# A change to a kernel

A Trainium2 kernel in Tile. Each change is traced through the code before it is run; then its result is given, and at the end why.

## The inputs

From the reference program:

~~~python
D_MODEL = 1024
BATCH = 1
SEQ = 512
DEPTH = 2
HEAD_DIM = 64
D_FF = 2816
ROPE_THETA = 10000.0
NORM_EPS = 1e-6
NEG_INF = -1e30
A_HEADS = 4
A_VDIM = 2 * HEAD_DIM
A_OUT = A_HEADS * A_VDIM
A_QBLOCK = 128
A_SIZES = (2 * A_HEADS * HEAD_DIM, 2 * A_HEADS * HEAD_DIM, A_OUT)
A_COLS = sum(A_SIZES)
B_HEADS = 8
B_DIM = B_HEADS * HEAD_DIM
B_W_RANK = 64
B_A_RANK = 64
B_G_RANK = 128
B_GN_EPS = 64e-5
B_SIZES = (B_DIM, B_DIM, B_DIM, B_W_RANK, B_A_RANK, B_G_RANK)
B_COLS = sum(B_SIZES)
AB_COLS = A_COLS + B_COLS
C_HEADS = 8
C_KV_GROUPS = 2
C_HPG = C_HEADS // C_KV_GROUPS
C_OUT = C_HEADS * HEAD_DIM
C_KVW = C_KV_GROUPS * HEAD_DIM
CMP_BLOCK = 32
CMP_STRIDE = 16
CMP_HIDDEN = 256
SLC_BLOCK = 64
N_SELECT = 16
WINDOW = 512
C_QBLOCK = 64
FORCE_BONUS = 1e4
C_SIZES = (C_OUT, C_KVW, C_KVW, C_KVW, C_KVW, C_KVW, C_KVW, 3 * C_HEADS)
C_COLS = sum(C_SIZES)
D_HEADS = 4
D_QK = 64
D_V = 128
D_OUT = D_HEADS * D_V
D_CHUNK = 64
D_CONV = 4
D_COLS = sum(D_SIZES)
~~~

The reference program's inputs, by name, type and shape:

~~~text
x: float32 [1, 512, 1024]
ffa_norm: float32 [2, 1024]
ffa_gate: float32 [2, 1024, 2816]
ffa_up: float32 [2, 1024, 2816]
ffa_down: float32 [2, 2816, 1024]
mix_norm: float32 [2, 1024]
ffb_norm: float32 [2, 1024]
ffb_gate: float32 [2, 1024, 2816]
ffb_up: float32 [2, 1024, 2816]
ffb_down: float32 [2, 2816, 1024]
ab_w_in: float32 [1, 1024, 3328]
ab_w_out: float32 [1, 1024, 1024]
diff_lam: float32 [1, 4, 64]
diff_subln: float32 [1, 128]
rwkv_mu: float32 [1, 1792]
rwkv_w0: float32 [1, 512]
rwkv_w2: float32 [1, 64, 512]
rwkv_a0: float32 [1, 512]
rwkv_a2: float32 [1, 64, 512]
rwkv_g2: float32 [1, 128, 512]
rwkv_kk: float32 [1, 512]
rwkv_ka: float32 [1, 512]
rwkv_rk: float32 [1, 8, 64]
rwkv_lnw: float32 [1, 512]
rwkv_lnb: float32 [1, 512]
cd_w_in: float32 [1, 1024, 2848]
cd_w_out: float32 [1, 1024, 1024]
nsa_pe_k: float32 [1, 32, 64]
nsa_w1_k: float32 [1, 2048, 256]
nsa_w2_k: float32 [1, 256, 64]
nsa_pe_v: float32 [1, 32, 64]
nsa_w1_v: float32 [1, 2048, 256]
nsa_w2_v: float32 [1, 256, 64]
mlstm_conv_w: float32 [1, 4, 512]
mlstm_conv_b: float32 [1, 512]
mlstm_ig_b: float32 [1, 4]
mlstm_fg_b: float32 [1, 4]
mlstm_norm: float32 [1, 512]
final_norm: float32 [1024]
~~~

## The kernel

This version passes the check below. Parts that the changes do not touch are left out, as marked.

~~~python
import math
from contextlib import ExitStack, contextmanager
import numpy as np
import concourse.bass as bass
import concourse.tile as tile
from concourse import mybir
F32 = mybir.dt.float32
FR = mybir.dt.float32r
BF = mybir.dt.bfloat16
AF = mybir.ActivationFunctionType
ALU = mybir.AluOpType
AX = mybir.AxisListType
P = 128
T = 512
NT = T // P
D = 1024
KD = D // P
DFF = 2816
NF = DFF // P
HF = NF // 2
EPS = 1e-6
NEG = -1e30
LC = 64
NCH = T // LC
EH = math.exp(-0.5)
N_CMP = 31
LEVELS = (2, 4, 8, 16, 32)
def _rope(pos):
    inv = (10000.0 ** (-np.arange(0, 64, 2, dtype=np.float32) / 64)).astype(np.float32)
    ang = np.asarray(pos, np.float32)[:, None] * inv[None, :]
    ang = np.concatenate([ang, ang], axis=-1).astype(np.float32)
    sgn = np.concatenate([-np.ones(32, np.float32), np.ones(32, np.float32)])
    cos, sin = np.cos(ang).T, np.sin(ang).T
    return np.tile(cos, (2, 1)), np.tile(sin, (2, 1)), np.tile(sin * sgn[:, None], (2, 1))
def _pack(parts):
    cols, at = [], {}
    n = 0
    for name, a in parts:
        a = np.asarray(a, np.float32).reshape(P, -1)
        at[name] = (n, a.shape[1])
        n += a.shape[1]
        cols.append(a)
    return np.ascontiguousarray(np.concatenate(cols, axis=1)), at
def _constants():
    p = np.arange(P)
    c128 = np.arange(P)
    s, t = (p % LC)[:, None], np.arange(LC)[None, :]
    main = [
        ("ident", np.eye(P)),
        ("ones", np.ones((P, P))),
        ("causal", np.where(c128[None, :] <= p[:, None], 0.0, NEG)),
        ("causal_t", np.where(p[:, None] <= c128[None, :], 0.0, NEG)),
    ]
    cos, sin, sins = _rope(np.arange(T))
    rope = [("cos", cos), ("sin", sins)]
    rwkv = [
        ("blk", (p[:, None] // LC == c128[None, :] // LC)),
        ("score", np.concatenate([s < t, s <= t], axis=1)),
        ("lower", s > t),
        ("x1", (t % 2 == 1) & (s == t - 1)),
        ("y1", (s % 2 == 1) & (t == s - 1)),
        ("eye2", s == t),
        ("lev", np.stack([(t // b % 2 == 1) & (s // b == t // b - 1) for b in LEVELS], axis=1)),
        ("reset", np.tile((np.arange(T) % LC != 0), (P, 1))),
    ]
    end = 16 * np.arange(N_CMP) + 31
    ccos, csin, _ = _rope(end)
    tok = np.arange(NT)[None, :, None] * P + p[:, None, None]
    valid = np.zeros((P, NT, 32), bool)
    valid[:, :, :N_CMP] = end[None, None, :] <= tok
    nsa = [
        ("ccos", np.concatenate([ccos, np.zeros((P, 1))], axis=1)),
        ("csin", np.concatenate([csin, np.zeros((P, 1))], axis=1)),
        ("cadd", np.where(valid, 0.0, NEG)),
        ("cmul", valid),
        ("sel", np.where(p[:, None] == np.arange(4 * P)[None, :] // P, 1.0, 0.0)),
    ]
    return {"main": _pack(main), "rope": _pack(rope), "rwkv": _pack(rwkv), "nsa": _pack(nsa)}
CONST = _constants()
HALF = (slice(0, 64), slice(64, 128))
LAM0 = 0.8 - 0.6 * math.exp(-0.3 * 0)
H64 = lambda ap: ap.rearrange("p (c t) -> p c t", t=LC)
BUFS = {
    "raw": 3, "wsp": 3, "tmp": 3, "xi": NT, "g": 2, "u": 2, "hhi": HF, "hlo": HF,
    "rkv": 4, "wag": 2, "tr": 6, "tg": 2, "pc": 2, "AR": 2, "Sr0": 2, "Sr1": 2, "X": 3, "Y": 2, "w1": 2, "S": 3, "Sq": 2,
    "bonus": 1, "qk": 2, "sm_m": 4, "sm_e": 2, "smT": 1, "z": 2, "ss": 2, "junk": 1,
    "mqk": 4, "mvt": 2, "og": 4, "mw": 4, "mz": 2, "nq": 4, "nk": 2, "nv": 2, "ce": 2, "cst": 2, "cet": 2, "non": 4, "nz": 2,
    "tn": 2, "junk1": 2, "oc": 2, "om": 2, "oa": 1, "ob": 1,
}
BANKS0 = {"mm": 2, "pi": 2, "pc": 1, "py": 1, "s": 2}
BANKS1 = {"mm": 2, "s": 2, "t": 2, "ov": 1, "ms": 1}
AHEAD = {"inv": 500, "chain": 1000}
ORDER0 = [("in", 0), ("prep", 0), ("in", 1), ("inv", 0), ("din", 0), ("chain", 0), ("in", 2), ("inv", 1), ("attn", 0),
          ("chain", 1), ("din", 1), ("in", 3), ("inv", 2), ("attn", 1), ("chain", 2), ("out", 0),
          ("inv", 3), ("din", 2), ("attn", 2), ("chain", 3), ("out", 1), ("din", 3), ("attn", 3), ("out", 2), ("out", 3)]
class Trunk:
    def __init__(self, ctx, tc, a):
        self.tc, self.nc, self.a = tc, tc.nc, a
        nc = self.nc
        pool = lambda name, bufs, **kw: ctx.enter_context(tc.tile_pool(name=name, bufs=bufs, **kw))
# ... lines 101 to 103 left out
        self.raw = pool("raw", BUFS["raw"])
# ... lines 105 to 110 left out
        main, at = self.load_const(self.cp, "main")
        self.ident, self.ones = main["ident"], main["ones"]
        self.eps = self.cp.tile([P, 1], F32, name="eps")
        nc.vector.memset(self.eps, EPS)
        self.identb = self.cp.tile([P, P], BF, name="identb")
        nc.vector.tensor_copy(self.identb, self.ident)
        self.causal = self.cp.tile([P, P], BF, name="causal")
        nc.vector.tensor_copy(self.causal, main["causal"])
        self.causal_t = main["causal_t"]
    @contextmanager
    def phase(self, name, **banks):
        with self.tc.tile_pool(name=name, bufs=1, reuse_waits="tile") as pool, \
                self.tc.tile_pool(name=name + "_ps", bufs=1, space=bass.MemoryType.PSUM, reuse_waits="tile") as ps:
            self.pool, self.ps, self.banks = pool, ps, banks
            yield pool
    def psum(self, tag="mm"):
        return self.ps.tile([P, T], F32, name="ps", tag="ps_" + tag, bufs=self.banks[tag])
    def temp(self):
        return self.tmp.tile([P, T], F32, name="t", tag="t")
    def tile(self, name, shape=(P, T), dt=F32):
        return self.pool.tile(list(shape), dt, name=name, bufs=BUFS.get(name, 1))
    def log_exp_table(self):
        self.tc.keep_in_program_order(self.nc.scalar.preload_act_table_set("natural_log_exp_and_others"))
    def load_const(self, pool, name):
        arr, at = CONST[name]
        t = pool.tile([P, arr.shape[1]], F32, name=f"c_{name}")
        self.nc.sync.dma_start(t, self.a[f"c_{name}"])
        return {k: t[:, o:o + n] for k, (o, n) in at.items()}, at
    def load_vectors(self):
        nc, a = self.nc, self.a
        rows = [
            ("ffa", a["ffa_norm"].rearrange("l (r p) -> (l r) p", p=P), 16),
            ("mix", a["mix_norm"].rearrange("l (r p) -> (l r) p", p=P), 16),
# ... lines 144 to 147 left out
            ("a0", a["rwkv_a0"][0].rearrange("(r p) -> r p", p=P), 4),
            ("kk", a["rwkv_kk"][0].rearrange("(r p) -> r p", p=P), 4),
            ("ka", a["rwkv_ka"][0].rearrange("(r p) -> r p", p=P), 4),
            ("rk", a["rwkv_rk"][0].rearrange("(r h) p -> r (h p)", h=2), 4),
# ... lines 152 to 167 left out
        self.vecs = self.cp.tile([P, total], F32, name="vecs")
        nc.vector.tensor_copy(self.vecs, p[:, :total])
    def vec(self, name, i):
        c = self.vat[name] + i
        return self.vecs[:, c:c + 1]
    def mm3(self, out, w, x, start, stop):
        mm = self.nc.tensor.matmul
        mm(out, w[0], x[0], start=start, stop=False)
        mm(out, w[0], x[1], start=False, stop=False)
        mm(out, w[1], x[0], start=False, stop=stop)
    def weights(self, srcs, shape):
# ... lines 179 to 181 left out
        raw = self.raw.tile([P, D], F32, name="wraw")
# ... lines 183 to 186 left out
        hi = self.wsp.tile([P, D], FR, name="whi")
        lo = self.wsp.tile([P, D], FR, name="wlo")
# ... lines 189 to 191 left out
    def column_weights(self, w, *cols):
        if len(cols) == 1 and isinstance(cols[0], int):
            cols = ((0, cols[0], P),)
        return self.weights([(o, w[:, c:c + n].rearrange("(k p) c -> p k c", p=P)) for o, c, n in cols], (KD, P))
    def split_x(self, src, k, scale=None):
        nc = self.nc
        hi = self.xwp.tile([P, T], FR, name="xhi", tag="xhi")
        lo = self.xwp.tile([P, T], FR, name="xlo", tag="xlo")
        if scale is None:
            nc.scalar.activation(hi, src, AF.Copy)
            nc.vector.tensor_sub(lo, src, hi.bitcast(F32))
        else:
            nc.scalar.activation(hi, src, AF.Copy, scale=scale)
            nc.vector.scalar_tensor_tensor(lo, src, scale, hi.bitcast(F32), op0=ALU.mult, op1=ALU.subtract)
        return hi, lo
    def set_x(self, k, xt, norm=None):
# ... lines 208 to 217 left out
        if k == KD - 1 and norm is not None:
# ... lines 219 to 222 left out
            self.rstd = self.cp.tile([P, T], F32, name="rstd")
            nc.vector.reciprocal(self.rstd, s)
    def load_x(self, norm):
        nc = self.nc
        with self.phase("start", mm=8):
            self.load_vectors()
            xs = []
            for t in range(NT):
                xi = self.tile("xi", (P, D))
                nc.sync.dma_start(xi, self.a["x"][0, t * P:(t + 1) * P, :])
                xs.append(xi)
            for k in range(KD):
# ... lines 235 to 237 left out
                xt = self.xp.tile([P, T], F32, name="x")
                nc.vector.tensor_copy(xt, p)
                self.set_x(k, xt, norm)
    def ffn(self, wg, wu, wd, norm):
        nc = self.nc
        with self.phase("ffn", mm=8):
            for half in range(2):
                hs = []
                for i in range(HF):
                    ft = half * HF + i
                    ws = [self.column_weights(w, ft * P) for w in (wg, wu)]
                    pg, pu = self.psum(), self.psum()
                    cut = KD - 1 if ft == 0 else KD
                    for k0, k1 in ((0, cut), (cut, KD)):
                        for p, w in zip((pg, pu), ws):
                            for k in range(k0, k1):
                                self.mm3(p, (w[0][:, k], w[1][:, k]), self.xw[k], k == 0, k == KD - 1)
                    g = self.tile("g")
                    nc.vector.tensor_mul(g, pg, self.rstd)
                    nc.scalar.activation(g, g, AF.Silu)
                    u = self.tile("u")
                    nc.vector.tensor_mul(u, pu, self.rstd)
                    nc.vector.tensor_mul(u, u, g)
                    hi, lo = self.tile("hhi", dt=FR), self.tile("hlo", dt=FR)
                    nc.scalar.activation(hi, u, AF.Copy)
                    nc.vector.tensor_sub(lo, u, hi.bitcast(F32))
                    hs.append((hi, lo))
                for dp in range(0, KD, 2):
                    pd = [self.psum(), self.psum()]
                    for i0 in range(0, HF, 4):
                        n = min(4, HF - i0)
                        r0 = (half * HF + i0) * P
                        w = self.weights([(0, wd[r0:r0 + n * P, dp * P:dp * P + 256].rearrange(
                            "(k p) c -> p k c", p=P))], (n, 256))
                        for j, p in enumerate(pd):
                            for i in range(n):
                                self.mm3(p, (w[0][:, i, j * P:j * P + P], w[1][:, i, j * P:j * P + P]), hs[i0 + i],
                                         i0 + i == 0, i0 + i == HF - 1)
                    for j, p in enumerate(pd):
                        x = self.x[dp + j]
                        nc.vector.scalar_tensor_tensor(x, p, 0.5, x, op0=ALU.mult, op1=ALU.add)
                        if half:
                            self.set_x(dp + j, x, norm)
    def project(self, *cols):
        w = self.column_weights(self.w_in, *cols)
        p = self.psum("mm")
        for k in range(KD):
            self.mm3(p, (w[0][:, k], w[1][:, k]), self.xw[k], k == 0, k == KD - 1)
        return p
    def scaled(self, name, *cols, scale=None):
        p = self.project(*cols)
        t = self.tile(name) if name else self.temp()
        if scale is None:
            self.nc.vector.tensor_mul(t, p, self.rstd)
        else:
            self.nc.vector.scalar_tensor_tensor(t, p, scale, self.rstd, op0=ALU.mult, op1=ALU.mult)
        return t
    def out_project(self, w, rows, outs, last, norm):
        nc = self.nc
        os_, ws = [], []
        ohi = self.wsp.tile([P, D], FR, name="whi")
        olo = self.wsp.tile([P, D], FR, name="wlo")
        for i, (r, o) in enumerate(zip(rows, outs)):
            hi, lo = ohi[:, i * T:(i + 1) * T], olo[:, i * T:(i + 1) * T]
            nc.scalar.activation(hi, o, AF.Copy)
            nc.vector.tensor_sub(lo, o, hi.bitcast(F32))
            os_.append((hi, lo))
            ws.append(self.weights([(0, w[r * P:(r + 1) * P, :].rearrange("p (k c) -> p k c", k=KD))], (KD, P)))
        for d in range(KD):
            p = self.psum("mm")
            for i, (ow, w_) in enumerate(zip(os_, ws)):
                self.mm3(p, (w_[0][:, d], w_[1][:, d]), ow, i == 0, i == len(os_) - 1)
            x = self.x[d]
            nc.vector.tensor_add(x, x, p)
            if last:
                self.set_x(d, x, norm)
    def rope(self, t, out_name, temp):
        nc = self.nc
        sw = self.tile(temp) if temp else self.temp()
        for b in range(4):
            nc.sync.dma_start(sw[b * 32:b * 32 + 32, :], t[(b ^ 1) * 32:(b ^ 1) * 32 + 32, :])
        out = self.tile(out_name)
        nc.vector.tensor_mul(sw, sw, self.trig["sin"])
        nc.vector.tensor_mul(out, t, self.trig["cos"])
        nc.vector.tensor_add(out, out, sw)
        return out
    def to_tokens(self, t, out, stream, rows=P):
        nc = self.nc
        p = self.psum(stream)
        for i in range(NT):
            nc.tensor.transpose(p[:, i * rows:(i + 1) * rows], t[:rows, i * P:(i + 1) * P], self.ident[:rows, :rows])
        nc.scalar.activation(out, p[:, :NT * rows].rearrange("p (a b) -> p a b", b=rows), AF.Copy)
        return out
    def to_columns(self, toks, stream):
        p = self.psum(stream)
        for i, t in enumerate(toks):
            self.nc.tensor.transpose(p[:, i * P:(i + 1) * P], t, self.ident)
        return p
    def softmax_rows(self, q, k, i, z):
        nc = self.nc
        n = (i + 1) * P
        s = self.psum("s")
        nc.tensor.matmul(s[:, :n], q[:, i * P:n], k[:, :n], start=True, stop=False)
        nc.tensor.matmul(s[:, i * P:n], self.identb, self.causal, start=False, stop=True)
        m = self.tile("sm_m", (P, 1))
        nc.vector.tensor_reduce(m, s[:, :n], AX.X, ALU.max, negate=True)
        e = self.tile("sm_e")
        nc.scalar.activation(e[:, :n], s[:, :n], AF.Exp, bias=m, accum_out=z)
        return e
    def transpose_rows(self, e, i, stream):
        nc = self.nc
        p = self.psum(stream)
        for j in range(i + 1):
            nc.tensor.transpose(p[:, j * P:(j + 1) * P], e[:, j * P:(j + 1) * P], self.ident)
        t = self.tile("smT", (P, NT, P))
        nc.vector.tensor_copy(t[:, :i + 1, :].rearrange("p a b -> p (a b)"), p[:, :(i + 1) * P])
        return t
    def mix0(self, norm):
        a = self.a
        self.w_in, w_out = a["ab_w_in"][0], a["ab_w_out"][0]
        with self.phase("m0", **BANKS0):
            self.k0, _ = self.load_const(self.pool, "rwkv")
            self.trig, _ = self.load_const(self.pool, "rope")
            R, Dh, ob, oa = {}, {}, {}, {}
            self.diff_lambda()
            low = self.rwkv_low()
            for step, i in ORDER0:
# ... lines 365 to 369 left out
                elif step == "inv":
                    more = self.rwkv_prep(i + 1, R[i + 1], low) if i < 3 else iter(())
                    with self.tc.high_priority(AHEAD["inv"]):
                        for _ in self.rwkv_inverse(R[i]):
# ... lines 374 to 385 left out
    def shifted(self, c0, row, name):
        nc = self.nc
        p = self.project(c0)
        pr = self.tile("pr", (P, T + 1))
        nc.vector.memset(pr[:, 0:1], 0.0)
        nc.vector.tensor_mul(pr[:, 1:], p, self.rstd)
        t = self.temp()
        nc.scalar.activation(t, pr[:, :T], AF.Copy, scale=self.vec("mu", row))
        out = self.tile(name)
        nc.vector.scalar_tensor_tensor(out, pr[:, 1:], self.mu1[:, row:row + 1], t, op0=ALU.mult, op1=ALU.add)
        return out
    def rwkv_low(self):
        nc = self.nc
        self.mu1 = self.tile("mu1", (P, 14))
        m = self.vat["mu"]
        nc.vector.tensor_scalar(self.mu1, self.vecs[:, m:m + 14], -1.0, 1.0, op0=ALU.mult, op1=ALU.add)
        self.gneps = self.tile("gneps", (P, 2))
# ... lines 403 to 409 left out
    def rwkv_in(self, hp):
        return {"in": [self.shifted((3 + i) * T + hp * P, 4 * i + hp, "rkv") for i in range(3)]}
    def rwkv_prep(self, hp, R, low):
        nc = self.nc
        mm = nc.tensor.matmul
# ... lines 415 to 418 left out
        wag = R["wag"] = self.tile("wag", (P, 2, P))
# ... lines 420 to 424 left out
        sig = self.tile("tr")
# ... lines 426 to 428 left out
        av = self.tile("tr")
# ... lines 430 to 432 left out
        s = self.tile("tr")
        nc.vector.tensor_tensor_scan(s, K0["reset"], sig, 0.0, ALU.mult, ALU.add)
        end = H64(s)[:, :, LC - 1:LC]
        pc = R["pc"] = self.tile("pc", (P, NCH))
        nc.scalar.activation(pc, end.rearrange("p c o -> p (c o)"), AF.Exp, scale=-EH)
        d = self.tile("tr")
        nc.vector.tensor_sub(H64(d), H64(s), end.to_broadcast([P, NCH, LC]))
        AR = R["AR"] = self.tile("AR", (P, NCH, P))
        BK = R["BK"] = self.tile("BK", (P, NCH, P))
        e = self.tile("tr")
        nc.scalar.activation(e, d, AF.Exp, scale=-EH)
        nc.vector.tensor_mul(AR[:, :, LC:], H64(r), H64(e))
        nc.vector.tensor_sub(sig, d, sig)
        nc.scalar.activation(sig, sig, AF.Exp, scale=-EH)
        nc.scalar.activation(d, d, AF.Exp, scale=EH)
        sq = self.tile("tr")
        nc.scalar.activation(sq, k, AF.Square, scale=self.vec("kk", hp))
# ... lines 450 to 453 left out
        nc.scalar.activation(sq, sq, AF.Exp, scale=-0.5)
        nc.vector.scalar_tensor_tensor(sq, k, self.vec("kk", hp), sq, op0=ALU.mult, op1=ALU.mult)
# ... lines 456 to 467 left out
        bonus = R["bonus"] = self.tile("bonus")
        nc.vector.tensor_mul(bonus, p, v)
    def rwkv_inverse(self, R):
        nc = self.nc
        mm = nc.tensor.matmul
        K0 = self.k0
        AR, BK = R["AR"], R["BK"]
# ... lines 475 to 477 left out
        for j, h in enumerate(HALF):
            Sa.append(self.tile(f"Sa{j}", square))
            Sr.append(self.tile(f"Sr{j}", square))
# ... lines 481 to 492 left out
        A = self.tile("A", square)
        nc.vector.tensor_mul(A, H64(p), bc(K0["lower"]))
        X, Y = self.tile("X", square), self.tile("Y", square)
# ... lines 496 to 500 left out
        def products(lhs, rhs):
            p = self.psum("pi")
            for c in range(NCH):
                for h in HALF:
                    mm(p[h, c * LC:(c + 1) * LC], lhs[h, c, :], rhs[h, c, :], start=True, stop=True)
            return H64(p)
        for li, b in enumerate(LEVELS):
            yield
            p = products(A, X)
            W = self.tile("W", square)
            nc.vector.tensor_mul(W, p, bc(K0["lev"][:, li * LC:(li + 1) * LC]))
            p = products(Y, W)
            X2 = self.tile("X", square)
            nc.vector.tensor_add(X2, X, p)
            if b < LEVELS[-1]:
                p = products(W, Y)
                Y2 = self.tile("Y", square)
                nc.vector.tensor_add(Y2, Y, p)
                Y = Y2
            X = X2
        R["X"] = X
    def rwkv_chain(self, hp, R, low):
        nc = self.nc
        mm = nc.tensor.matmul
# ... lines 525 to 528 left out
        BT = self.tile("BT", (P, NCH, P))
# ... lines 530 to 534 left out
        UV = self.tile("UV", (P, NCH, P))
        vs = self.tile("tg").rearrange("p (m o t) -> p m o t", o=2, t=LC)
# ... lines 537 to 539 left out
        for w_, src in ((0, v), (1, vs.rearrange("p m o t -> p (m o t)"))):
# ... lines 541 to 552 left out
        BV = self.tile("BV")
        nc.scalar.activation(BV, p, AF.Copy)
        py = self.psum("py")
        S = S2 = None
        for c in range(NCH):
            w1 = BV[:, c * LC:(c + 1) * LC]
            if S is not None:
# ... lines 560 to 562 left out
                w2 = self.tile("w1", (P, LC))
# ... lines 564 to 570 left out
            if c < NCH - 1:
# ... lines 572 to 574 left out
                S2 = self.tile("S", (P, LC))
# ... lines 576 to 578 left out
                else:
                    sd = self.tile("Sq", (P, LC))
# ... lines 581 to 586 left out
            S = S2
        y, q = self.tile("tg"), self.tile("tg")
# ... lines 589 to 596 left out
        nc.scalar.activation(q, q, AF.Exp, scale=-0.5)
# ... lines 598 to 601 left out
        out = self.tile("ob")
        nc.vector.tensor_mul(out, p, y)
        return out
    def diff_lambda(self):
        nc, a = self.nc, self.a
        lm = self.temp()[:, :256].rearrange("p (j d) -> p j d", d=64)
        nc.sync.dma_start(lm, a["diff_lam"].rearrange("o j d -> o (j d)").to_broadcast([P, 256]).rearrange(
            "p (j d) -> p j d", d=64))
        ls = self.tile("ls", (P, 2))
# ... lines 611 to 613 left out
        self.nlam = self.tile("nlam", (P, 1))
        nc.vector.tensor_sub(self.nlam, ls[:, 1:2], ls[:, 0:1])
        nc.vector.tensor_scalar(self.nlam, self.nlam, -LAM0, None, op0=ALU.add)
        self.sub8 = self.tile("sub8", (P, 1))
        nc.vector.tensor_scalar(self.sub8, self.vec("subln", 0), 1.0 - LAM0, None, op0=ALU.mult)
    def diff_in(self, h):
        q = self.rope(self.scaled(None, h * P, scale=0.125), "qk", None)
        k = self.rope(self.scaled(None, T + h * P), "qk", None)
        v = self.to_tokens(self.scaled(None, 2 * T + h * P), self.tile("vtok", (P, NT, P)), "s")
        return q, k, v
    def diff_attend(self, q, k, v):
        nc = self.nc
        mm = nc.tensor.matmul
        on = self.tile("on", (P, NT, P))
        for i in range(NT):
            n = (i + 1) * P
            z = self.tile("z", (P, 2))
            e0, e1 = [self.softmax_rows(q[h], k[h], i, z[:, c:c + 1]) for c, h in enumerate(HALF)]
            nc.vector.reciprocal(z, z)
            z0, z1 = z[:, 0:1], z[:, 1:2]
            nc.vector.tensor_mul(z1, z1, self.nlam)
            nc.vector.tensor_scalar(e0[:, :n], e0[:, :n], z0, None, op0=ALU.mult)
            nc.vector.scalar_tensor_tensor(e0[:, :n], e1[:, :n], z1, e0[:, :n], op0=ALU.mult, op1=ALU.add)
            et = self.transpose_rows(e0, i, "s")
            po = self.psum("s")
            for j in range(i + 1):
                mm(po[:, :P], et[:, j, :], v[:, j, :], start=j == 0, stop=j == i)
            ss = self.tile("ss", (P, 1))
            junk = self.tile("junk", (P, P))
            nc.scalar.activation(junk, po[:, :P], AF.Square, accum_out=ss)
            nc.scalar.activation(ss, ss, AF.Ln, bias=self.eps, scale=1.0 / P)
            nc.scalar.activation(ss, ss, AF.Exp, scale=-0.5)
            nc.vector.tensor_scalar(on[:, i, :], po[:, :P], ss, None, op0=ALU.mult)
        p = self.to_columns([on[:, i, :] for i in range(NT)], "s")
        out = self.tile("oa")
        nc.vector.tensor_scalar(out, p, self.sub8, None, op0=ALU.mult)
        return out
    def mix1(self, norm):
        a = self.a
        self.w_in, w_out = a["cd_w_in"][0], a["cd_w_out"][0]
        with self.phase("m1", **BANKS1):
            self.k1, _ = self.load_const(self.pool, "nsa")
            self.trig, _ = self.load_const(self.pool, "rope")
            gates = self.mix1_gates()
            N = self.nsa_in()
            self.log_exp_table()
            oc = self.nsa(N, gates)
            qk = self.mlstm_in()
            og = self.mlstm_out_gates()
            self.log_exp_table()
            om = [self.mlstm_head(h, gates, qk, self.mlstm_values(h), og[h]) for h in range(2)]
            self.out_project(w_out, (4, 5), om, False, norm)
            om = [self.mlstm_head(h, gates, qk, self.mlstm_values(h), og[h]) for h in range(2, 4)]
            self.out_project(w_out, (6, 7), om, False, norm)
            for i in (0, 2):
                self.out_project(w_out, (i, i + 1), [o() for o in oc[i:i + 2]], i == 2, norm)
    def mix1_gates(self):
        nc, a = self.nc, self.a
        g = self.scaled("gates", (0, 1280, 24), (32, 2328, 4), (64, 2332, 4))
        bias = self.tile("gbias", (P, 1))
        nc.sync.dma_start(bias[32:36, :], a["mlstm_ig_b"].rearrange("o h -> h o"))
        nc.sync.dma_start(bias[64:68, :], a["mlstm_fg_b"].rearrange("o h -> h o"))
        nc.scalar.activation(g[:24, :], g[:24, :], AF.Sigmoid)
        gt = self.to_tokens(g, self.tile("gt", (P, NT, 24)), "s", rows=24)
        li, lf = self.temp()[:4, :], self.temp()[:4, :]
        y, b = self.tile("tn")[:4, :], self.tile("tn")[:4, :]
        m = self.tile("fm", (4, T))
        nc.vector.tensor_scalar(li, g[32:36, :], bias[32:36, :], None, op0=ALU.add)
        nc.vector.tensor_scalar(y, g[64:68, :], bias[64:68, :], None, op0=ALU.add)
        nc.scalar.activation(lf, y, AF.Abs)
        nc.scalar.activation(lf, lf, AF.Exp, scale=-1.0)
        nc.scalar.activation(lf, lf, AF.Ln, bias=1.0)
        nc.vector.scalar_tensor_tensor(lf, y, 0.0, lf, op0=ALU.min, op1=ALU.subtract)
        nc.vector.memset(y, 1.0)
        nc.vector.tensor_tensor_scan(b, y, lf, 0.0, ALU.mult, ALU.add)
        nc.vector.tensor_sub(li, li, b)
        nc.vector.tensor_tensor_scan(m, li, li, 0.0, ALU.max, ALU.max)
        nc.vector.tensor_add(b, b, m)
        ccol = self.to_tokens(li, self.tile("ccol", (P, NT, 4)), "s", rows=4)
        mcol = self.to_tokens(b, self.tile("mcol", (P, NT, 4)), "s", rows=4)
        nc.scalar.activation(mcol, mcol, AF.Exp, scale=-1.0)
        return gt, m, ccol, mcol
    def mlstm_in(self):
        nc = self.nc
        qk = []
        for i in range(4):
            p = self.project(1304 + i * P)
            pr = self.tile("cpr", (P, T + 3))
            nc.vector.memset(pr[:, :3], 0.0)
            nc.vector.tensor_mul(pr[:, 3:], p, self.rstd)
            t = self.tile("mqk")
            nc.scalar.activation(t, pr[:, :T], AF.Identity, scale=self.vec("cw", i), bias=self.vec("cb", i))
            for j in range(1, 4):
                nc.vector.scalar_tensor_tensor(t, pr[:, j:j + T], self.vec("cw", 4 * j + i), t, op0=ALU.mult, op1=ALU.add)
            qk.append(t)
        for t in qk:
            nc.scalar.activation(t, t, AF.Silu)
        return qk
    def mlstm_out_gates(self):
        og = []
        for h in range(4):
            og.append(self.scaled("og", 2336 + h * P))
        for t in og:
            self.nc.scalar.activation(t, t, AF.Sigmoid)
        return og
    def mlstm_values(self, h):
        v = self.scaled("tv", 1816 + h * P)
        vt = self.tile("mvt", (P, NT, P + 1))
        self.nc.vector.memset(vt[:, :, P:], 1.0)
        self.to_tokens(v, vt[:, :, :P], "ms")
        return vt
    def mlstm_head(self, h, gates, qk, vt, og):
        nc = self.nc
        mm = nc.tensor.matmul
        _, m, ccol, mcol = gates
        rows = HALF[h % 2]
        q, k = qk[h // 2][rows], qk[2 + h // 2][rows]
        p = self.psum("ms")
        mm(p, self.k1["sel"][:4, h * P:(h + 1) * P], m, start=True, stop=True)
        pm = self.tile("pm")
        nc.scalar.activation(pm, p, AF.Copy)
        dm = self.tile("dm")
        nc.vector.tensor_sub(dm.rearrange("p (a b) -> p a b", b=P), pm.rearrange("p (a b) -> p a b", b=P),
                             self.causal_t[:, None, :].to_broadcast([P, NT, P]))
        ws = []
        for r in range(NT):
            s0 = r * P
            w = self.tile("mw")
            c = ccol[:, r, h:h + 1]
            nc.scalar.activation(w[:, s0:s0 + P], dm[:, s0:s0 + P], AF.Exp, bias=c, scale=-1.0)
            if r < NT - 1:
                nc.scalar.activation(w[:, s0 + P:], pm[:, s0 + P:], AF.Exp, bias=c, scale=-1.0)
            p = self.psum("ms")
            mm(p[:, s0:], k[:, s0:s0 + P], q[:, s0:], start=True, stop=True)
            nc.vector.scalar_tensor_tensor(w[:, s0:], p[:, s0:], 0.125, w[:, s0:], op0=ALU.mult, op1=ALU.mult)
            ws.append(w)
        hn = self.tile("hn", (P, NT, P))
        z = self.tile("mz", (P, 2, NT))
        for s in range(NT):
            p = self.psum("ms")
            for r in range(s + 1):
                mm(p[:, :P + 1], ws[r][:, s * P:(s + 1) * P], vt[:, r, :], start=r == 0, stop=r == s)
            zs = z[:, 0, s:s + 1]
            nc.scalar.activation(zs, p[:, P:P + 1], AF.Abs)
            nc.vector.tensor_max(zs, zs, mcol[:, s, h:h + 1])
            nc.vector.reciprocal(zs, zs)
            nc.vector.tensor_scalar(hn[:, s, :], p[:, :P], zs, None, op0=ALU.mult)
            junk = self.tile("junk", (P, P))
            nc.scalar.activation(junk, hn[:, s, :], AF.Square, accum_out=z[:, 1, s:s + 1])
        nc.scalar.activation(z[:, 1, :], z[:, 1, :], AF.Ln, bias=self.eps, scale=1.0 / P)
        nc.scalar.activation(z[:, 1, :], z[:, 1, :], AF.Exp, scale=-0.5)
        nc.vector.tensor_mul(hn, hn, z[:, 1, :][:, :, None].to_broadcast([P, NT, P]))
        p = self.to_columns([hn[:, s, :] for s in range(NT)], "ms")
        out = self.tile("om")
        nc.vector.scalar_tensor_tensor(out, p, self.vec("mn", h), og, op0=ALU.mult, op1=ALU.mult)
        return out
    def compress(self, zt, side):
        nc, a = self.nc, self.a
        z2 = self.tile("z2", (P, 2, T))
        nc.scalar.activation(z2[:64, 0, :], zt[:64, :], AF.Copy)
        nc.sync.dma_start(z2[64:, 0, :T - 1], zt[:64, 1:])
        nc.sync.dma_start(z2[:64, 1, :], zt[64:, :])
        nc.scalar.activation(z2[64:, 1, :T - 1], zt[64:, 1:], AF.Copy)
        pe = self.tile("pe", (P, 16))
        pr = self.tile("pe_raw", (16, P))
        nc.sync.dma_start(pr, a[f"nsa_pe_{side}"][0].rearrange("(m o) d -> m (o d)", o=2))
        p = self.psum("s")
        nc.tensor.transpose(p[:, :16], pr, self.ident[:16, :16])
        nc.vector.tensor_copy(pe, p[:, :16])
        zs = self.tile("zs", (P, 16, 2, N_CMP))
        for m in range(16):
            nc.vector.tensor_scalar(zs[:, m], z2[:, :, 2 * m:2 * m + 16 * (N_CMP - 1) + 1:16], pe[:, m:m + 1], None, op0=ALU.add)
        w1 = a[f"nsa_w1_{side}"][0].rearrange("(m p) c -> p m c", p=P)
        ph = [self.psum("mm"), self.psum("mm")]
        for m0 in range(0, 16, 4):
            raw = self.raw.tile([P, D], F32, name="wraw")
            rv = raw.rearrange("p (k c) -> p k c", k=4)
            nc.sync.dma_start(rv, w1[:, m0:m0 + 4, :])
            for m in range(4):
                for i in range(2):
                    nc.tensor.matmul(ph[i][:, :2 * N_CMP], rv[:, m, i * P:(i + 1) * P],
                                     zs[:, m0 + m].rearrange("p g n -> p (g n)"), start=m0 + m == 0, stop=m0 + m == 15)
        hid = self.tile("hid", (P, 2, 2 * N_CMP))
        for i in range(2):
            nc.scalar.activation(hid[:, i, :], ph[i][:, :2 * N_CMP], AF.Gelu_apprx_tanh)
        return hid
    def nsa_in(self):
        nc, a = self.nc, self.a
        mm = nc.tensor.matmul
        kc, vc = [self.scaled("tn", 512 + i * P) for i in range(2)]
        w2 = self.tile("w2", (P, 2, 3, 64))
        nc.sync.dma_start(w2[:, :, 0, :], a["nsa_w2_k"][0].rearrange("(i p) d -> p i d", p=P))
        nc.sync.dma_start(w2[:, :, 2, :], a["nsa_w2_v"][0].rearrange("(i p) d -> p i d", p=P))
        nc.vector.tensor_scalar(w2[:, :, 1, :32], w2[:, :, 0, 32:], -1.0, None, op0=ALU.mult)
        nc.vector.tensor_copy(w2[:, :, 1, 32:], w2[:, :, 0, :32])
        hid = self.compress(kc, "k")
        p = self.psum("s")
        for w_ in range(2):
            for g in range(2):
                for i in range(2):
                    mm(p[64 * g:64 * g + 64, w_ * 32:w_ * 32 + N_CMP], w2[:, i, w_, :], hid[:, i, g * N_CMP:(g + 1) * N_CMP],
                       start=i == 0, stop=i == 1)
        kcmp = self.tile("kcmp", (P, 2, N_CMP))
        nc.vector.tensor_mul(kcmp[:, 0, :], p[:, :N_CMP], self.k1["ccos"][:, :N_CMP])
        nc.vector.tensor_mul(kcmp[:, 1, :], p[:, 32:32 + N_CMP], self.k1["csin"][:, :N_CMP])
        nc.vector.tensor_add(kcmp[:, 0, :], kcmp[:, 0, :], kcmp[:, 1, :])
        hid = self.compress(vc, "v")
        p = self.psum("s")
        for h in range(4):
            for g in range(2):
                for i in range(2):
                    mm(p[32 * h:32 * h + N_CMP, g * 64:g * 64 + 64], hid[:, i, g * N_CMP:(g + 1) * N_CMP], w2[:, i, 2, :],
                       start=i == 0, stop=i == 1, tile_position=(0, 32 * h))
        vcmp = self.tile("vcmp", (P, 2, 4, 64))
        nc.vector.memset(vcmp, 0.0)
        for h in range(4):
            r = slice(32 * h, 32 * h + N_CMP)
            nc.scalar.activation(vcmp[r, :, h, :], p[r, :P].rearrange("p (g e) -> p g e", g=2), AF.Copy)
        ks, kw = [self.rope(self.scaled("tn", c), "nk", "tn") for c in (768, 1024)]
        vs, vw = [self.to_tokens(self.scaled("tn", c), self.tile("nv", (P, NT, P)), "s") for c in (896, 1152)]
        q = [self.rope(self.scaled("tn", (0, 64 * h, 64), (64, 256 + 64 * h, 64), scale=0.125), "nq", "tn") for h in range(4)]
        return q, kcmp, vcmp, ks, vs, kw, vw
    def nsa(self, N, gates):
        nc = self.nc
        mm = nc.tensor.matmul
        q, kcmp, vcmp, ks, vs, kw, vw = N
        gt = gates[0]
        toks = []
        for i in range(NT):
            cols = slice(i * P, (i + 1) * P)
            gi = gt[:, i, :].rearrange("p (h b) -> p h b", b=3)
            e = self.tile("ce", (P, 8, 32))
            ev = e[:, :, :N_CMP]
            bc = lambda t, n=8: t[:, i * 32:i * 32 + N_CMP][:, None, :].to_broadcast([P, n, N_CMP])
            for g in range(2):
                p = self.psum("s")
                p3 = p[:, :P].rearrange("p (h n) -> p h n", n=32)
                for h in range(4):
                    mm(p3[:, h, :N_CMP], q[h][HALF[g], cols], kcmp[HALF[g], 0, :], start=True, stop=True)
                nc.vector.tensor_add(ev[:, 4 * g:4 * g + 4], p3[:, :, :N_CMP], bc(self.k1["cadd"], 4))
            st = self.tile("cst", (P, 2, 8))
            nc.vector.tensor_reduce(st[:, 0, :], ev, AX.X, ALU.max)
            nc.vector.tensor_sub(ev, ev, st[:, 0, :][:, :, None].to_broadcast([P, 8, N_CMP]))
            nc.scalar.activation(ev, ev, AF.Exp)
            nc.vector.tensor_reduce(st[:, 1, :], ev, AX.X, ALU.add)
            nc.vector.reciprocal(st[:, 1, :], st[:, 1, :])
            nc.vector.tensor_mul(st[:, 1, :], st[:, 1, :], gi[:, :, 0])
            nc.vector.tensor_mul(ev, ev, bc(self.k1["cmul"]))
            nc.vector.tensor_mul(ev, ev, st[:, 1, :][:, :, None].to_broadcast([P, 8, N_CMP]))
            nc.vector.memset(e[:, :, N_CMP:], 0.0)
            p = self.psum("t")
            for g in range(2):
                nc.tensor.transpose(p[:, g * P:(g + 1) * P], e[:, 4 * g:4 * g + 4, :].rearrange("p h n -> p (h n)"), self.ident)
            et = self.tile("cet", (P, 2, P))
            nc.scalar.activation(et.rearrange("p g q -> p (g q)"), p[:, :256], AF.Copy)
            po = self.psum("t")
            for g in range(2):
                mm(po[:, g * 256:(g + 1) * 256], et[:, g, :], vcmp[:, g].rearrange("p h e -> p (h e)"), start=True, stop=True)
            on = self.tile("non")
            nc.scalar.activation(on, po, AF.Copy)
            for b, (kk, vv) in enumerate(((ks, vs), (kw, vw))):
                z = self.tile("nz", (P, 8))
                po = self.psum("ov")
                for h in range(4):
                    for g in range(2):
                        hh = 4 * g + h
                        e = self.softmax_rows(q[h][HALF[g]], kk[HALF[g]], i, z[:, hh:hh + 1])
                        et = self.transpose_rows(e, i, "t")
                        for j in range(i + 1):
                            mm(po[:, hh * 64:hh * 64 + 64], et[:, j, :], vv[:, j, g * 64:g * 64 + 64], start=j == 0, stop=j == i)
                nc.vector.reciprocal(z, z)
                nc.vector.tensor_mul(z, z, gi[:, :, b + 1])
                t = self.tile("tn")
                nc.vector.tensor_mul(t.rearrange("p (h e) -> p h e", e=64), po.rearrange("p (h e) -> p h e", e=64),
                                     z[:, :, None].to_broadcast([P, 8, 64]))
                nc.vector.tensor_add(on, on, t)
            toks.append(on)
        def column_tile(k):
            p = self.to_columns([on[:, k * P:(k + 1) * P] for on in toks], "t")
            out = self.tile("oc")
            self.nc.scalar.activation(out, p, AF.Copy)
            return out
        return [lambda k=k: column_tile(k) for k in range(4)]
    def finish(self, out):
        nc, a = self.nc, self.a
        with self.phase("end", mm=8):
            w = self.tile("fw", (P, D))
            nc.sync.dma_start(w, a["final_norm"].rearrange("(o d) -> o d", o=1).to_broadcast([P, D]))
            xs = [self.tile("xi", (P, D)) for _ in range(NT)]
            for k in range(KD):
                p = self.psum()
                for t in range(NT):
                    nc.tensor.transpose(p[:, t * P:(t + 1) * P], self.x[k][:, t * P:(t + 1) * P], self.ident)
                for t in range(NT):
                    cols = slice(k * P, (k + 1) * P)
                    nc.vector.tensor_mul(xs[t][:, cols], p[:, t * P:(t + 1) * P], w[:, cols])
            p = self.psum()
            for t in range(NT):
                nc.tensor.matmul(p[:, t:t + 1], self.acc[:, t * P:(t + 1) * P], self.ones[:, :1], start=True, stop=True)
            r = self.tile("fr", (P, NT))
            nc.scalar.activation(r, p[:, :NT], AF.Sqrt, bias=self.eps, scale=1.0 / D)
            nc.vector.reciprocal(r, r)
            for t in range(NT):
                if t % 2:
                    nc.scalar.activation(xs[t], xs[t], AF.Copy, scale=r[:, t:t + 1])
                else:
                    nc.vector.tensor_scalar(xs[t], xs[t], r[:, t:t + 1], None, op0=ALU.mult)
                nc.sync.dma_start(out[0, t * P:(t + 1) * P, :], xs[t])
def tile_trunk(tc, a, out):
    with ExitStack() as ctx:
        tr = Trunk(ctx, tc, a)
        norm = lambda name, layer: (lambda k: tr.vec(name, KD * layer + k))
        tr.load_x(norm("ffa", 0))
        for layer in range(2):
            tr.ffn(a["ffa_gate"][layer], a["ffa_up"][layer], a["ffa_down"][layer], norm("mix", layer))
            (tr.mix0, tr.mix1)[layer](norm("ffb", layer))
            tr.ffn(a["ffb_gate"][layer], a["ffb_up"][layer], a["ffb_down"][layer], norm("ffa", 1) if layer == 0 else None)
        tr.finish(out)
_INS = ['x', 'ffa_norm', 'ffa_gate', 'ffa_up', 'ffa_down', 'mix_norm', 'ffb_norm', 'ffb_gate', 'ffb_up', 'ffb_down',
# ... lines 933 to 936 left out
_OUTS = [((1, 512, 1024), 'float32')]
def kernel(**inputs):
# ... lines 939 to 941 left out
    from concourse.bass_utils import run_bass_kernel_spmd as _run
    nc = _bacc.Bacc("TRN2", target_bir_lowering=False, num_devices=1)
    arrays, aps = {}, {}
    given = {name: np.ascontiguousarray(inputs[name]) for name in _INS}
    given.update({f"c_{name}": arr for name, (arr, _) in CONST.items()})
    for name, a in given.items():
        arrays[f"in_{name}_dram"] = a
        aps[name] = nc.dram_tensor(f"in_{name}_dram", a.shape, _mybir.dt.from_np(a.dtype), kind="ExternalInput").ap()
    (shape, dtype), = _OUTS
    out = nc.dram_tensor("out_0_dram", shape, _mybir.dt.from_np(np.dtype(dtype)), kind="ExternalOutput").ap()
# ... lines 952 to 956 left out
~~~

## The check

Each version is built for the chip and then run in the instruction-level simulator with its race detector on. The run must end, and the outputs must be finite and agree with the reference within bounds. A version can fail by a data race, a semaphore race, a deadlock, NaN or inf, wrong values, a read of memory that it has not written, or a refusal by the build. The simulator fills memory that was never written with NaN and refuses most reads of bytes that still belong to an earlier tile. Tile gives a tile its slot at its first write; tiles of one tag take their slots in the order in which the code first writes them, while other ready work may be reordered; a deadlock over slots is found when the kernel is built.

## Change 1, to the kernel above

~~~diff
--- before.py
+++ after.py
@@ -73,7 +73,6 @@
         ("csin", np.concatenate([csin, np.zeros((P, 1))], axis=1)),
         ("cadd", np.where(valid, 0.0, NEG)),
         ("cmul", valid),
-        ("sel", np.where(p[:, None] == np.arange(4 * P)[None, :] // P, 1.0, 0.0)),
     ]
     return {"main": _pack(main), "rope": _pack(rope), "rwkv": _pack(rwkv), "nsa": _pack(nsa)}
 CONST = _constants()
@@ -84,8 +83,8 @@
     "raw": 3, "wsp": 3, "tmp": 3, "xi": NT, "g": 2, "u": 2, "hhi": HF, "hlo": HF,
     "rkv": 4, "wag": 2, "tr": 6, "tg": 2, "pc": 2, "AR": 2, "Sr0": 2, "Sr1": 2, "X": 3, "Y": 2, "w1": 2, "S": 3, "Sq": 2,
     "bonus": 1, "qk": 2, "sm_m": 4, "sm_e": 2, "smT": 1, "z": 2, "ss": 2, "junk": 1,
-    "mqk": 4, "mvt": 2, "og": 4, "mw": 4, "mz": 2, "nq": 4, "nk": 2, "nv": 2, "ce": 2, "cst": 2, "cet": 2, "non": 4, "nz": 2,
-    "tn": 2, "junk1": 2, "oc": 2, "om": 2, "oa": 1, "ob": 1,
+    "mqk": 4, "og": 4, "mw": 4, "mz": 2, "nq": 4, "nk": 2, "nv": 2, "ce": 2, "cst": 2, "cet": 2, "non": 4, "nz": 2,
+    "kvc": 2, "om": 4, "mvt": 3, "junk1": 2, "oc": 1, "oa": 1, "ob": 1,
 }
 BANKS0 = {"mm": 2, "pi": 2, "pc": 1, "py": 1, "s": 2}
 BANKS1 = {"mm": 2, "s": 2, "t": 2, "ov": 1, "ms": 1}
@@ -306,7 +305,7 @@
         for d in range(KD):
             p = self.psum("mm")
             for i, (ow, w_) in enumerate(zip(os_, ws)):
-                self.mm3(p, (w_[0][:, d], w_[1][:, d]), ow, i == 0, i == len(os_) - 1)
+                self.mm3(p, (w_[0][:, d], w_[1][:, d]), ow, i == 0, i == len(rows) - 1)
             x = self.x[d]
             nc.vector.tensor_add(x, x, p)
             if last:
@@ -661,12 +660,16 @@
             qk = self.mlstm_in()
             og = self.mlstm_out_gates()
             self.log_exp_table()
-            om = [self.mlstm_head(h, gates, qk, self.mlstm_values(h), og[h]) for h in range(2)]
-            self.out_project(w_out, (4, 5), om, False, norm)
-            om = [self.mlstm_head(h, gates, qk, self.mlstm_values(h), og[h]) for h in range(2, 4)]
-            self.out_project(w_out, (6, 7), om, False, norm)
+            vt = [self.mlstm_values(h) for h in range(2)]
+            om = []
+            for h in range(4):
+                om.append(self.mlstm_head(h, gates, qk, vt[h], og[h]))
+                if h < 2:
+                    vt.append(self.mlstm_values(h + 2))
             for i in (0, 2):
-                self.out_project(w_out, (i, i + 1), [o() for o in oc[i:i + 2]], i == 2, norm)
+                self.out_project(w_out, (4 + i, 5 + i), om[i:i + 2], False, norm)
+            for i in (0, 2):
+                self.out_project(w_out, (i, i + 1), (o() for o in oc[i:i + 2]), i == 2, norm)
     def mix1_gates(self):
         nc, a = self.nc, self.a
         g = self.scaled("gates", (0, 1280, 24), (32, 2328, 4), (64, 2332, 4))
@@ -676,7 +679,7 @@
         nc.scalar.activation(g[:24, :], g[:24, :], AF.Sigmoid)
         gt = self.to_tokens(g, self.tile("gt", (P, NT, 24)), "s", rows=24)
         li, lf = self.temp()[:4, :], self.temp()[:4, :]
-        y, b = self.tile("tn")[:4, :], self.tile("tn")[:4, :]
+        y, b = self.tile("pm")[:4, :], self.tile("dm")[:4, :]
         m = self.tile("fm", (4, T))
         nc.vector.tensor_scalar(li, g[32:36, :], bias[32:36, :], None, op0=ALU.add)
         nc.vector.tensor_scalar(y, g[64:68, :], bias[64:68, :], None, op0=ALU.add)
@@ -717,7 +720,7 @@
             self.nc.scalar.activation(t, t, AF.Sigmoid)
         return og
     def mlstm_values(self, h):
-        v = self.scaled("tv", 1816 + h * P)
+        v = self.scaled(None, 1816 + h * P)
         vt = self.tile("mvt", (P, NT, P + 1))
         self.nc.vector.memset(vt[:, :, P:], 1.0)
         self.to_tokens(v, vt[:, :, :P], "ms")
@@ -729,7 +732,7 @@
         rows = HALF[h % 2]
         q, k = qk[h // 2][rows], qk[2 + h // 2][rows]
         p = self.psum("ms")
-        mm(p, self.k1["sel"][:4, h * P:(h + 1) * P], m, start=True, stop=True)
+        mm(p, self.ident[:4, h:h + 1].to_broadcast([4, P]), m, start=True, stop=True)
         pm = self.tile("pm")
         nc.scalar.activation(pm, p, AF.Copy)
         dm = self.tile("dm")
@@ -784,7 +787,7 @@
         for m in range(16):
             nc.vector.tensor_scalar(zs[:, m], z2[:, :, 2 * m:2 * m + 16 * (N_CMP - 1) + 1:16], pe[:, m:m + 1], None, op0=ALU.add)
         w1 = a[f"nsa_w1_{side}"][0].rearrange("(m p) c -> p m c", p=P)
-        ph = [self.psum("mm"), self.psum("mm")]
+        ph = [self.psum("t"), self.psum("t")]
         for m0 in range(0, 16, 4):
             raw = self.raw.tile([P, D], F32, name="wraw")
             rv = raw.rearrange("p (k c) -> p k c", k=4)
@@ -800,7 +803,10 @@
     def nsa_in(self):
         nc, a = self.nc, self.a
         mm = nc.tensor.matmul
-        kc, vc = [self.scaled("tn", 512 + i * P) for i in range(2)]
+        ks, kw = [self.rope(self.scaled(None, c), "nk", None) for c in (768, 1024)]
+        vs, vw = [self.to_tokens(self.scaled(None, c), self.tile("nv", (P, NT, P)), "s") for c in (896, 1152)]
+        q = [self.rope(self.scaled(None, (0, 64 * h, 64), (64, 256 + 64 * h, 64), scale=0.125), "nq", None) for h in range(4)]
+        kc, vc = [self.scaled("kvc", 512 + i * P) for i in range(2)]
         w2 = self.tile("w2", (P, 2, 3, 64))
         nc.sync.dma_start(w2[:, :, 0, :], a["nsa_w2_k"][0].rearrange("(i p) d -> p i d", p=P))
         nc.sync.dma_start(w2[:, :, 2, :], a["nsa_w2_v"][0].rearrange("(i p) d -> p i d", p=P))
@@ -829,19 +835,34 @@
         for h in range(4):
             r = slice(32 * h, 32 * h + N_CMP)
             nc.scalar.activation(vcmp[r, :, h, :], p[r, :P].rearrange("p (g e) -> p g e", g=2), AF.Copy)
-        ks, kw = [self.rope(self.scaled("tn", c), "nk", "tn") for c in (768, 1024)]
-        vs, vw = [self.to_tokens(self.scaled("tn", c), self.tile("nv", (P, NT, P)), "s") for c in (896, 1152)]
-        q = [self.rope(self.scaled("tn", (0, 64 * h, 64), (64, 256 + 64 * h, 64), scale=0.125), "nq", "tn") for h in range(4)]
         return q, kcmp, vcmp, ks, vs, kw, vw
     def nsa(self, N, gates):
         nc = self.nc
         mm = nc.tensor.matmul
         q, kcmp, vcmp, ks, vs, kw, vw = N
         gt = gates[0]
-        toks = []
-        for i in range(NT):
+        toks = [None] * NT
+        for i in reversed(range(NT)):
             cols = slice(i * P, (i + 1) * P)
             gi = gt[:, i, :].rearrange("p (h b) -> p h b", b=3)
+            on = toks[i] = self.tile("non")
+            for b, (kk, vv) in enumerate(((ks, vs), (kw, vw))):
+                z = self.tile("nz", (P, 8))
+                po = self.psum("ov")
+                for h in range(4):
+                    for g in range(2):
+                        hh = 4 * g + h
+                        e = self.softmax_rows(q[h][HALF[g]], kk[HALF[g]], i, z[:, hh:hh + 1])
+                        et = self.transpose_rows(e, i, "t")
+                        for j in range(i + 1):
+                            mm(po[:, hh * 64:hh * 64 + 64], et[:, j, :], vv[:, j, g * 64:g * 64 + 64], start=j == 0, stop=j == i)
+                nc.vector.reciprocal(z, z)
+                nc.vector.tensor_mul(z, z, gi[:, :, b + 1])
+                t = self.tile("no") if b else on
+                nc.vector.tensor_mul(t.rearrange("p (h e) -> p h e", e=64), po.rearrange("p (h e) -> p h e", e=64),
+                                     z[:, :, None].to_broadcast([P, 8, 64]))
+                if b:
+                    nc.vector.tensor_add(on, on, t)
             e = self.tile("ce", (P, 8, 32))
             ev = e[:, :, :N_CMP]
             bc = lambda t, n=8: t[:, i * 32:i * 32 + N_CMP][:, None, :].to_broadcast([P, n, N_CMP])
@@ -869,25 +890,7 @@
             po = self.psum("t")
             for g in range(2):
                 mm(po[:, g * 256:(g + 1) * 256], et[:, g, :], vcmp[:, g].rearrange("p h e -> p (h e)"), start=True, stop=True)
-            on = self.tile("non")
-            nc.scalar.activation(on, po, AF.Copy)
-            for b, (kk, vv) in enumerate(((ks, vs), (kw, vw))):
-                z = self.tile("nz", (P, 8))
-                po = self.psum("ov")
-                for h in range(4):
-                    for g in range(2):
-                        hh = 4 * g + h
-                        e = self.softmax_rows(q[h][HALF[g]], kk[HALF[g]], i, z[:, hh:hh + 1])
-                        et = self.transpose_rows(e, i, "t")
-                        for j in range(i + 1):
-                            mm(po[:, hh * 64:hh * 64 + 64], et[:, j, :], vv[:, j, g * 64:g * 64 + 64], start=j == 0, stop=j == i)
-                nc.vector.reciprocal(z, z)
-                nc.vector.tensor_mul(z, z, gi[:, :, b + 1])
-                t = self.tile("tn")
-                nc.vector.tensor_mul(t.rearrange("p (h e) -> p h e", e=64), po.rearrange("p (h e) -> p h e", e=64),
-                                     z[:, :, None].to_broadcast([P, 8, 64]))
-                nc.vector.tensor_add(on, on, t)
-            toks.append(on)
+            nc.vector.tensor_add(on, on, po)
         def column_tile(k):
             p = self.to_columns([on[:, k * P:(k + 1) * P] for on in toks], "t")
             out = self.tile("oc")
~~~

### Trace

1. The hunks, in order.
   - The `sel` constant (512 fp32 columns) leaves `c_nsa`.
   - `BUFS`: `tn` and its 2 slots go; `kvc` 2 arrives; `mvt` 2→3, `om` 2→4, `oc` 2→1.
   - `out_project`: the stop flag uses `len(rows)`.
   - `mix1`: values are made two heads ahead, all output projections come last, and the last two take a generator.
   - `mix1_gates`: `y`, `b` move to tags `pm`, `dm`.
   - `mlstm_values`: tag `tv` becomes `temp()`.
   - `mlstm_head`: the stationary operand becomes a broadcast column of `ident`.
   - `compress`: `ph` moves from PSUM tag `mm` to `t`.
   - `nsa_in`: ks, kw, vs, vw and q come first, through `temp()`; kc and vc use `kvc`.
   - `nsa`: token blocks run 3..0, selected and window branches first, a new tag `no`, and the compressed part added from PSUM.

2. Is `sel` read elsewhere? Its one printed reader was in `mlstm_head`, which is rewritten. `load_const` takes its width from `arr.shape[1]`, and `kernel` declares `c_nsa` from the same array, so both are 320 columns: 32+32+128+128. Offsets of the other four are unchanged because `sel` was last.

3. Is the new stationary operand right? `self.ident[:4, h:h+1].to_broadcast([4, P])` gives lhsT[k, j] = 1 where k == h, for all 128 j. The old slice `sel[:4, h*P:(h+1)*P]` held p == column//P, which is k == h. The output is row h of `m` on every partition. Partitions come from dim 0 (4 rows, one row per step), and the free step is 0, an element step along the partition as the Trainium skill's SBUF page requires of later dims. Both operands are fp32 and start at partition 0. K=4, M=128, N=512 fill one bank. Closed on the values; the skill states no ban on a zero step for a stationary operand, but has no explicit permission either, so a small doubt remains.

4. Does the list-to-generator change starve anything? `zip(rows, outs)` draws one `o()` at a time. Trip 0: `column_tile` writes `oc` slot 0, ScalarE writes `hi`, VectorE writes `lo`, both reading `oc`; weights 0 follow. Trip 1: `oc` is needed again, and its holder's readers are all earlier in the code. So one slot suffices. Had a list been built, two tiles would need two slots; the parentheses `(o() for o in oc[i:i + 2])` close this. `len(rows)` is 2 and `len(os_)` was 2, so stop falls on i=1 as before. `whi` takes ohi, w0, w1: exactly 3 slots. The second call's ohi waits on the eight d trips of the first, which need nothing later.

5. Head pipeline. Before head 0: vt0, vt1 in slots 0 and 1. After head 0: vt2 in slot 2. After head 1: vt3 in slot 0, whose reader was head 0. At h=2 and h=3 nothing is appended, and `vt[2]`, `vt[3]` exist. `om` holds four tiles in four slots, read only afterwards. Rows: i=0 gives (4, 5) with om[0:2]; i=2 gives (6, 7) with om[2:4]. The single `ms` bank is taken in the order values 0, values 1, head 0, values 2, head 1, values 3, heads 2 and 3; each holder's evacuation precedes the next request, so no cycle. The values still need old `xw` and `rstd`; the only `last=True` projection is the final one, so `set_x` runs after all projections.

6. `temp()` has three slots. In rope, `t` and `sw` live together: t1 slot 0, sw1 slot 1, t2 slot 2, sw2 slot 0 after rope 1's multiply and DMAs. At most two are needed per result. In gates, `li` and `lf` are two; both end before or at their transposes. `mlstm_values` needs one. Closed.

7. `pm` and `dm` in gates: `y` is written by `tensor_scalar(y, ...)` before Abs reads it; `b` is written by the scan first. Rows 0..3 only are written and read. `m` lives in `fm`, and `ccol`/`mcol` are copies, so head 0 may take `pm` and `dm` once those readers end.

8. `compress` holds both `t` banks across 16 steps of m. Each accumulation group has its own bank, so no start flag clears another's bits. Other work inside that span uses `raw` and tag `s`, not `t`. Both Gelu reads release the banks before compress "v" takes them; the nsa transposes come later in code order. No cycle.

9. `nsa`, trip i=3: `on` slot 0. b=0: `t = on`, so the multiply from `po` and `z` writes all 512 columns before any read. b=1: `t` is `no`, then `on += t`. Compressed part: gates are already folded into `st[:, 1, :]`, two matmuls cover columns 0..255 and 256..511 of `po`, then `tensor_add(on, on, po)`. That has one PSUM and one SBUF tensor input, within the PSUM page's limit of one PSUM input. The sum is selected + window + compressed, the same three terms. Trips 2, 1, 0 fill `non` slots 1, 2, 3; `toks[i]` keeps token order. In the last trip n=128, and reads of `e` and `smT` are limited to the written part. `ov` has one bank: `z` is multiplied into `t` before the next `po`.

10. Moved names: `w2`, `hid`, `kcmp`, `vcmp` still have writers before readers; `tn` has no printed user left in mix1. kc and vc are two live tiles in `kvc` 2.

11. Space, bytes per partition in phase m1. Removed: sel 2048, tn 4096, tv 2048, oc 2048 = 10240. Added: kvc 4096, no 2048, om 4096, mvt 4·129·4 = 2064, total 12304. Net growth is 2064. The printed m1 tags then come to about 113912 unpadded. Printed pools outside the phase, if x and xw hold eight tiles each, give roughly 97200. The sum, near 211100, sits just under the 208 KiB mark (212992), but the pool lines in `__init__` are left out, so it cannot be formed exactly. Phase m0, which already builds, has printed tags of about 110148 before the unseen low-rank tiles; two such [128, 512] tiles would bring it to 114244, above m1 after the change. That suggests room, without proving it.

12. Table order: sigmoid, Exp/Ln and Gelu work in gates and `nsa_in` stays before the first preload; Silu and Sigmoid stay before the second. The moved steps add only copies.

13. Weighing: no slot cycle, unwritten read or altered value was found. The riskiest new access is the single-slot `oc`, closed by the generator in `out_project`'s loop. The residual risks are the space total and the zero-step stationary operand, both build refusals. The forecast is a pass.

Verdict before the run: it passes the check (chance of passing: 79 in 100).

### Result

The version passed the check.

## Why change 1 passed

A near version deadlocked:

~~~text
DeadlockException: Deadlock detected!
Tile mvt_13963 (needed by I-13964, InstMemset from kernel.py::721) is waiting for a slot of tag 'mvt' (without tag= or offset=, a tile's tag is its name) of pool 'm1' (bufs=3); all of that tag's slots are held by mvt_13840, mvt_13881, mvt_13922.
Tile wraw_14381 (needed by I-14382, InstDMACopy from kernel.py::185) is waiting for a slot of tag 'wraw' (without tag= or offset=, a tile's tag is its name) of pool 'raw' (bufs=3); all of that tag's slots are held by wraw_14291, wraw_14299, wraw_14373.
[cut]
~~~

From that version to this one:

~~~diff
--- before.py
+++ after.py
@@ -306,5 +306,5 @@
             p = self.psum("mm")
             for i, (ow, w_) in enumerate(zip(os_, ws)):
-                self.mm3(p, (w_[0][:, d], w_[1][:, d]), ow, i == 0, i == len(os_) - 1)
+                self.mm3(p, (w_[0][:, d], w_[1][:, d]), ow, i == 0, i == len(rows) - 1)
             x = self.x[d]
             nc.vector.tensor_add(x, x, p)
@@ -661,10 +661,14 @@
             og = self.mlstm_out_gates()
             self.log_exp_table()
-            vt = [self.mlstm_values(h) for h in range(4)]
-            om = [self.mlstm_head(h, gates, qk, vt[h], og[h]) for h in range(4)]
+            vt = [self.mlstm_values(h) for h in range(2)]
+            om = []
+            for h in range(4):
+                om.append(self.mlstm_head(h, gates, qk, vt[h], og[h]))
+                if h < 2:
+                    vt.append(self.mlstm_values(h + 2))
             for i in (0, 2):
                 self.out_project(w_out, (4 + i, 5 + i), om[i:i + 2], False, norm)
             for i in (0, 2):
-                self.out_project(w_out, (i, i + 1), [o() for o in oc[i:i + 2]], i == 2, norm)
+                self.out_project(w_out, (i, i + 1), (o() for o in oc[i:i + 2]), i == 2, norm)
     def mix1_gates(self):
         nc, a = self.nc, self.a
~~~

The place most likely to break is the `mvt` tag, which has 3 slots for four value tiles. Here `for h in range(2)` makes two tiles, and `if h < 2: vt.append(self.mlstm_values(h + 2))` makes the others after heads 0 and 1. The fourth tile takes the first one's slot, whose last reader, head 0, is already written ahead of it.

The near version built all four with `for h in range(4)` before any head. Its message names this: `mvt_13963`, needed by the memset in `mlstm_values`, waits while three `mvt` tiles hold every slot. Head 0, which would free one, likely cannot run: it needs the single `ms` bank after the fourth values' transpose. The ScalarE copy that empties that bank writes the waiting tile. That link is inferred from `BANKS1`, since the message is cut.

The same hunk turns the `oc` list into a generator. With `"oc": 1`, the list would write in code order a second tile before the first is read. That alone is no cycle by the same rule: the first tile's readers, the `hi` copy and the `lo` subtraction, do not need the second tile and may run while it waits. No printed message line names `oc`, and this part was not run alone.

The deciding rule comes from the check's text and the message: a tag's tiles are first written in code order, and a slot returns only after its readers.

The trace in hindsight. The forecast was right. Step 5 decided it by walking the `mvt` slots and the `ms` order; step 4 did the same for `oc`, and its finding that one slot suffices holds. Its sentence "Had a list been built, two tiles would need two slots" is not supported, because the first tile's readers do not depend on the second tile.

Step 11 is false in this number: "printed tags of about 110148". With each `square` tile taken as 2048 bytes, the tags add to 110268, and with two further tiles 114364, not "114244". `square` is left out, and the two low-rank tiles were a guess, as were the pools outside the phase. The m1 sum of 113912 and the growth of 2064 recount correctly.

The result settles both open doubts for the build and simulator: space, and the zero-step stationary operand from `ident`. It does not settle that operand on the chip.

To carry over. When tiles are produced ahead of their consumers, count those first written before the first consumer against the tag's slots, and check whether a one-bank PSUM tag puts the blocked producer ahead of that consumer. Where a list feeds a one-slot tag, check whether any reader of one item depends on a later item, directly or through the slots of another tag.
